# A change to a kernel

A Trainium2 kernel in Tile. Each change is traced through the code before it is run; then its result is given, and at the end why.

## The inputs

From the reference program:

~~~python
D_MODEL = 1024
BATCH = 1
SEQ = 2048
DEPTH = 1
DEC_BATCH = 8
DEC_SEQ = 8
PAST_LEN = 2048
PAGE_SIZE = 128
D_MIX = D_MODEL
A_WIDTH = D_MIX // 2
A_GROUPS = 4
A_GROUP_DIM = A_WIDTH // A_GROUPS
CHUNK = 128
B_WIDTH = D_MIX - A_WIDTH
B_HEADS = 8
B_HEAD_DIM = B_WIDTH // B_HEADS
ROT_DIM = B_HEAD_DIM // 4
ROPE_THETA = 500000.0
DILATED_CONFIGS = ((128, 1), (512, 4), (2048, 16))
WIN_MAX = 2048
MAX_DIL = 16
BAND = 128
EPS = 1e-6
IN_COLS = 3 * A_WIDTH + 4 * B_WIDTH
kernel_name = "hymba_gmlp_dilated_attn_step"
_drawn_inputs = setup_inputs
def setup_inputs(seed: int = 0) -> dict:
    key = jax.random.key(seed)
    ks = jax.random.split(key, 16)
    w_buf = min(WIN_MAX, PAST_LEN)
    nrm = jax.random.normal
    f32 = jnp.float32
    return {
        "x_prompt": nrm(ks[0], (BATCH, SEQ, D_MODEL), f32),
        "x_sample": nrm(ks[1], (DEC_BATCH, DEC_SEQ, D_MODEL), f32),
        "cache_k_win": nrm(ks[2], (DEC_BATCH, w_buf, B_HEADS, B_HEAD_DIM), f32),
        "cache_v_win": nrm(ks[3], (DEC_BATCH, w_buf, B_HEADS, B_HEAD_DIM), f32),
        "norm_g": 1.0 + 0.1 * nrm(ks[4], (D_MODEL,), f32),
        "w_in": nrm(ks[5], (D_MODEL, IN_COLS), f32) * D_MODEL ** -0.5,
        "ln_v_g": 1.0 + 0.1 * nrm(ks[6], (A_WIDTH,), f32),
        "ln_v_b": 0.1 * nrm(ks[7], (A_WIDTH,), f32),
        "w_spatial": 0.5 * nrm(ks[8], (A_GROUPS, CHUNK, CHUNK), f32) * CHUNK ** -0.5,
        "b_spatial": 1.0 + 0.1 * nrm(ks[9], (A_GROUPS, CHUNK), f32),
        "gn_a": 1.0 + 0.1 * nrm(ks[10], (A_WIDTH,), f32),
        "gn_b": 1.0 + 0.1 * nrm(ks[11], (B_WIDTH,), f32),
        "w_out": nrm(ks[12], (D_MIX, D_MODEL), f32) * D_MIX ** -0.5,
        "final_g": 1.0 + 0.1 * nrm(ks[13], (D_MODEL,), f32),
    }
def setup_inputs(seed=0):
    import zlib
    import numpy as np
    out = dict(_drawn_inputs(seed))
    spreads = {}
    factors = {}
    for name, (base, spread) in spreads.items():
        noise = np.random.default_rng([zlib.crc32(name.encode()), seed]).standard_normal(out[name].shape)
        drawn = base * np.exp(spread * noise) if base else spread * noise
        out[name] = __import__('jax').numpy.asarray(drawn.astype(out[name].dtype))
    for name, factor in factors.items():
        out[name] = (out[name] * factor).astype(out[name].dtype)
    return out
~~~

## The kernel

This version passes the check below. Parts that the changes do not touch are left out, as marked.

~~~python
import numpy as np
import concourse.bass as bass
import concourse.tile as tile
import concourse.bacc as bacc
from concourse import mybir
from concourse.bass_utils import run_bass_kernel_spmd
import concourse._compat as _compat
def _quiet(msg, *args, **kwargs):
    pass
_compat.warn_once_per_call_stack = _quiet
_compat.log.warn_once_per_call_stack = _quiet
dt = mybir.dt
# ... lines 13 to 16 left out
PSUM = bass.MemoryType.PSUM
DRAM = bass.MemoryType.DRAM
P = 128
D = 1024
S = 2048
NT = S // P
H = 8
E = 64
W = 512
DB = 8
T = 8
# ... lines 28 to 30 left out
GS = 0.7978845608028654
NEG = -1e30
LN1024 = 6.931471805599453
VW = 2 * E + 1
XB = 4
HB = 4
# ... lines 37 to 42 stand in the diff
QS = (1, 1, 0)
NG = 2
GL = 5
NE = -8
WPRI = 0
KB = 2
# ... lines 49 to 63 left out
class Filler:
# ... lines 65 to 69 left out
    def pull(self, cost):
        self.owed += cost * self.rate
        while self.owed > 0 and not self.done:
            try:
                self.owed -= next(self.gen)
# ... lines 75 to 78 left out
def kernel_body(tc, a):
    nc = tc.nc
    pe, act, dve, pool, sp = nc.tensor, nc.scalar, nc.vector, nc.gpsimd, nc.sync
    VQ, OQ, XQ = ((sp, act, pool)[i] for i in QS)
    cons = tc.alloc_tile_pool(name="cons", bufs=1)
    dram = tc.alloc_tile_pool(name="dram", bufs=1, space=DRAM)
    common = tc.alloc_tile_pool(name="common", bufs=3)
    wp = tc.alloc_tile_pool(name="wp", bufs=6)
    psP = tc.alloc_tile_pool(name="psP", bufs=2, space=PSUM)
    psT = tc.alloc_tile_pool(name="psT", bufs=2, space=PSUM)
    def const(pool_, name, shape, src, dtype=F32):
        t = pool_.tile(shape, dtype, name=name, bufs=1)
        sp.dma_start(t, src)
        return t
    ng = const(cons, "ng", [P, 8], a["ng"])
    powers = cons.tile([P, 2, 2], F32, name="powers")
    dve.memset(powers[:, 0], -0.5)
    dve.memset(powers[:, 1], 0.5)
    ones = cons.tile([P, P], F32, name="ones")
    dve.memset(ones, 1.0)
    ssa = cons.tile([P, NT + 1], F32, name="ssa")
    qsc = cons.tile([P, 3], F32, name="qsc")
    qsi = cons.tile([P, 5], F32, name="qsi")
    gc = cons.tile([P, 2], F32, name="gc")
# ... lines 103 to 110 left out
    vsd = dram.tile([64, W], F32, name="vsd")
    hd = dram.tile([S + 64, W], F32, name="hd")
    brd = dram.tile([12, S, 2 * (E + 2)], F32, name="brd")
    def rsqrt(out, src, n):
        pool.tensor_tensor(out, src, powers[:out.shape[0], 0, 0:n], op=ALU.pow)
    def keep(i, token):
# ... lines 117 to 131 stand in the diff
                sp.dma_start(raw, src[k * P:(k + 1) * P])
                junk = common.tile([P, W], BF16, name="junk", tag="junk", bufs=2)
                if k in dves:
                    dve.tensor_tensor_reduce(junk, raw, raw, 1.0, 0.0,
                                             op0=ALU.mult, op1=ALU.add, accum_out=gs[:, 0, k:k + 1])
                else:
                    act.activation(junk, raw, AF.Square, accum_out=gs[:, 0, k:k + 1])
                yield 0.0
            dve.tensor_tensor(gs[:, 1], gcol, gcol, op=ALU.mult)
            dve.tensor_tensor(gs[:, 0], gs[:, 0], gs[:, 1], op=ALU.mult)
            dve.tensor_reduce(sc[:, 2:3], gs[:, 0], axis=AX.X, op=ALU.add)
            ps = psT.tile([P, W], F32, name="ps_w", tag="T")
            pe.matmul(ps[:, 0:1], ones, sc[:, 2:3], start=True, stop=True)
            dve.tensor_scalar(sc[:, 3:4], ps[:, 0:1], 1e-30, None, op0=ALU.max)
            pool.tensor_tensor(sc[:, 4:5], sc[:, 3:4], powers[:, 1, 0:1], op=ALU.pow)
            dve.tensor_scalar(sc.bitcast(I32)[:, 1:2], sc.bitcast(I32)[:, 4:5], 0x7F800000, None,
                              op0=ALU.bitwise_and)
            dve.reciprocal(sc[:, 5:6], sc[:, 1:2])
            dve.tensor_scalar(gs[:, 1], gcol, sc[:, 5:6], WSC, op0=ALU.mult, op1=ALU.mult)
            dve.tensor_scalar(sc[:, 0:1], sc[:, 1:2], 1.0 / (WSC * XSC), None, op0=ALU.mult)
            lo = out[1] = pool_.tile([P, 8, W], F16, name=f"wl_{name}", tag="w")
            hi = out[0] = pool_.tile([P, 8, W], F16, name=f"wh_{name}", tag="w")
            for k in range(8):
                act.activation(hi[:, k], raws[k], AF.Copy, scale=gs[:, 1, k:k + 1])
                dve.scalar_tensor_tensor(lo[:, k], raws[k], gs[:, 1, k:k + 1], hi[:, k],
                                         op0=ALU.mult, op1=ALU.subtract)
                yield 0.0
        return out, steps()
    def load_xT(t):
        xt = []
        for g in range(2):
            if t < NT:
                x = ph1.tile([P, 4, P], F32, name="xt", tag="x", bufs=XB)
                sp.dma_start(x, a["xT"][t][:, 4 * g:4 * g + 4])
            else:
                x = ph1.tile([P, 4, 64], F32, name="xt", tag="x", bufs=XB)
                sp.dma_start(x, a["xsT"][:, 4 * g:4 * g + 4])
            xt.append(x)
        return xt
    def parts(xh, t):
        if t < NT:
            return [(xh[:, k], xh[:, 8 + k]) for k in range(8)]
        return [(xh[:, k], None) for k in range(8)]
    def load_parts(t):
        xh = common.tile([P, 16, P], F16, name="xh", tag="xh", bufs=HB)
        if t < NT:
            XQ.dma_start(xh, xd[t])
        else:
            sp.dma_start(xh[:, 0:8], xsd)
        return parts(xh, t)
    def split_half(xh, x, rb, t, g, e1, e2):
        c = slice(4 * g, 4 * g + 4)
        n = P if t < NT else 64
        e1.tensor_tensor(x, x, rb[:, None, 0:n].to_broadcast([P, 4, n]), op=ALU.mult)
        hi, lo = (xh[:, c], xh[:, 8 + 4 * g:12 + 4 * g]) if t < NT else (xh[:, c, 0:64], xh[:, c, 64:128])
        act.activation(hi, x, AF.Copy)
        e2.tensor_tensor(lo, x, hi, op=ALU.subtract)
        if g == 1:
            sp.dma_start(xd[t] if t < NT else xsd, xh if t < NT else xh[:, 0:8])
    def product(hT, w, out, step=4):
        hi, lo = w[:2]
        n = 0
        for k, (hh, hl) in enumerate(hT):
            ops = [(hh, hi), (hh, lo)] + ([(hl, hi)] if hl is not None else [])
# ... lines 196 to 209 stand in the diff
    c2 = tc.alloc_tile_pool(name="c2", bufs=1)
    mx_ = tc.alloc_tile_pool(name="mx", bufs=1)
    ph1 = tc.alloc_tile_pool(name="ph1", bufs=2)
    sam = tc.alloc_tile_pool(name="sam", bufs=2)
    samk = tc.alloc_tile_pool(name="samk", bufs=2, side="right")
    psA = tc.alloc_tile_pool(name="psA", bufs=1, space=PSUM)
    w_in = a["w_in"]
    def wring(k):
        tag, n = (("pr", 4), ("kt", 3), ("vr", 3))[k % 3]
# ... lines 219 to 225 stand in the diff
    def power_scale(i):
        dve.tensor_scalar(qsi[:, i:i + 1], WS[i][2][:, 1:2], 1.0 / 512.0, None, op0=ALU.mult)
        dve.reciprocal(qsc[:, i:i + 1], qsi[:, i:i + 1])
    def rope(qk, cos, sin, rows):
        v = qk.rearrange("p (n e) -> p n e", e=E)[:, :, 0:16]
        n = v.shape[1]
        ta = ph1.tile([P, 16, 16], F32, name="ropa", tag="ropa", bufs=1)
        tb = ph1.tile([P, 16, 16], F32, name="ropb", tag="ropb", bufs=1)
        dve.tensor_tensor(ta[:rows, :n], v, cos[:, None, :].to_broadcast([rows, n, 16]), op=ALU.mult)
        dve.tensor_tensor(tb[:rows, :n], v, sin[:, None, :].to_broadcast([rows, n, 16]), op=ALU.mult)
        dve.tensor_add(v[:, :, 0:8], ta[:rows, :n, 0:8], tb[:rows, :n, 8:16])
        dve.tensor_add(v[:, :, 8:16], ta[:rows, :n, 8:16], tb[:rows, :n, 0:8])
    def row_scale(t, x):
        n = P if t < NT else 64
        sq = [ph1.tile([P, 4, P], F32, name="sq", tag="sq") for _ in range(2)]
        for s_, x_ in zip(sq, x):
            act.activation(s_[:, :, :n], x_, AF.Square)
        a_, b_ = (s_[:, :, :n] for s_ in sq)
        pool.tensor_tensor(a_, a_, b_, op=ALU.add)
        dve.tensor_add(b_[:, 0:2], a_[:, 0:2], a_[:, 2:4])
        ps = psT.tile([P, W], F32, name="ps_r", tag="T")
        for k in range(2):
            keep(pe.matmul(ps[:n, 0:1], b_[:, k], ones[:, 0:1], start=(k == 0), stop=(k == 1)), "r")
# ... lines 249 to 254 stand in the diff
        pe.matmul(ps[:, 0:n], ones[:n], dg[:n, 0:n], start=True, stop=True)
# ... lines 256 to 272 stand in the diff
                rope(qk, srop[:, 0], srop[:, 1], rows)
                sp.dma_start((qsd, ksd)[i], qk)
                if i:
                    sp.dma_start(a["k_new"], qk)
                return
            rope(qk, ropc[:, t], rops[:, t], rows)
            if i:
                sp.dma_start(a["k_win"][t * P:(t + 1) * P], qk)
            return
        vt = VT[t] = ph1.tile([P, W], F32, name="vt", tag="vt")
        act.activation(vt[:rows], ps[:rows], AF.Copy, scale=rs)
        if t == NT:
            sp.dma_start(vsd, vt[:rows])
            sp.dma_start(a["v_new"], vt[:rows])
            return
        sp.dma_start(a["v_win"][t * P:(t + 1) * P], vt)
    def halves(t, i):
        if i < 2:
            qk = QK[t][:, i * W:(i + 1) * W]
            q3 = qk.rearrange("p (h e) -> p h e", h=H)
            s = qsc[:, i:i + 1]
            if i == 0:
                st = ph1.tile([P, H, P], F16, name="q16", tag="q16")
                act.activation(st[:, :, 0:E], q3, AF.Copy, scale=s)
                dve.scalar_tensor_tensor(st[:, :, E:P], q3, s, st[:, :, 0:E], op0=ALU.mult, op1=ALU.subtract)
                sp.dma_start(qd[t * P:(t + 1) * P].rearrange("s g c -> s (g c)"), st.rearrange("p h c -> p (h c)"))
            else:
                st = ph1.tile([P, H, 3, E], F16, name="k16", tag="k16", bufs=KB)
                act.activation(st[:, :, 0:3:2], q3[:, :, None, :].to_broadcast([P, H, 2, E]), AF.Copy, scale=s)
                dve.scalar_tensor_tensor(st[:, :, 1], q3, s, st[:, :, 0], op0=ALU.mult, op1=ALU.subtract)
                sp.dma_start(rearr(kd, t), st.rearrange("p h x c -> p (h x c)"))
            return
        r0 = t * P
        vt = VT[t]
        vs = ph1.tile([P, H, VW], F16, name="vs", tag="vs")
        v3 = vt.rearrange("p (h e) -> p h e", h=H)
        act.activation(vs[:, :, 0:E], v3, AF.Copy, scale=qsc[:, 2:3])
        dve.memset(vs[:, :, E:E + 1], 1.0)
        dve.scalar_tensor_tensor(vs[:, :, E + 1:VW], v3, qsc[:, 2:3], vs[:, :, 0:E],
                                 op0=ALU.mult, op1=ALU.subtract)
        sp.dma_start(vd[:, r0:r0 + P].rearrange("g s x -> s g x"), vs.rearrange("p (g h) x -> p g (h x)", g=4))
        sp.dma_start(vd1[r0:r0 + P].rearrange("(r a) g x -> a r (g x)", a=8), vs.rearrange("p h x -> p (h x)"))
# ... lines 315 to 326 left out
    def pull_sample(fill, c, lag):
        with tc.high_priority(offset=SPRI):
            fill.pull(c)
        behind.clear()
        if len(done) > lag:
            behind.append(done[-1 - lag])
    class Sample:
        def __init__(self, sam, samk, pso, prbufs, k0bufs, qbufs, vbufs):
            self.sam, self.samk, self.pso = sam, samk, pso
            self.prbufs, self.k0bufs, self.qbufs, self.vbufs = prbufs, k0bufs, qbufs, vbufs
            self.smask = const(sam, "smask", [64, 3 * P + 24], a["c_smask"])
            self.lt = sam.tile([P, 14, P], F32R, name="lt", bufs=1)
# ... lines 339 to 342 left out
        def kt(self, name):
            return (self.samk if name == "kt" else self.sam).tile([P, W], F32, name=name, tag=name, bufs=3)
        def pr(self):
            return self.samk.tile([P, W], F32, name="pr", tag="pr", bufs=self.prbufs)
        def setup(self):
            qt = self.sam.tile([64, W], F32, name="qt", tag="oe", bufs=1)
            sp.dma_start(qt, qsd)
            sn = self.sam.tile([64, H, T], F32, name="sn", tag="sn", bufs=1)
            late = []
            for j in range(T + 1):
                if j < T:
                    kb = self.kt("kt")
                    src = bass.AP(tensor=ksd.tensor, offset=ksd[j:j + 1, 0:1].offset,
# ... lines 356 to 365 left out
        def softmax(self, b, s):
            sam, smask = self.sam, self.smask
# ... lines 368 to 371 left out
            ps = psT.tile([64, 3 * P], F32, name="ps_s", tag="T")
# ... lines 373 to 411 left out
        def values(self, b):
            sam, lt = self.sam, self.lt
            po = self.pso.tile([P, W], F32, name="ps_o", tag="o", bufs=1)
            order = [(None, None, 13), (0, None, 0)] + [(1, r, 1 + r) for r in range(4)] + [
                (2, r, 5 + r) for r in range(T)]
            ops, vr = [], {}
            def load(u):
                rows = P if u else T
                vr[u] = self.kt("vr")
                src = cache_tile(cv, b, *order[u][:2]) if u else vsd[b * T:(b + 1) * T]
# ... lines 422 to 425 left out
            for u in range(14 + lag):
                if u < 14:
# ... lines 428 to 431 left out
                    vh = sam.tile([P, W], F32R, name="vh", tag="vh", bufs=self.vbufs)
                    vl = sam.tile([P, W], F32R, name="vl", tag="vl", bufs=self.vbufs)
# ... lines 434 to 445 left out
        def batches(self, bs, extra=iter(()), keys_done=int):
            sam = self.sam
# ... lines 448 to 456 left out
            def need(i):
# ... lines 458 to 460 left out
                if (b, r) not in qs:
                    q = qs[(b, r)] = self.samk.tile([P, 2, W], F32, name="qb", tag="qb", bufs=self.qbufs)
                    src = bass.AP(tensor=qsd.tensor, offset=qsd[b * T + r:b * T + r + 1, 0:1].offset,
# ... lines 464 to 467 left out
                        k = self.samk.tile([P, W], F32, name="k0", tag="k0", bufs=self.k0bufs)
# ... lines 469 to 473 left out
            for i in range(len(units) + 24):
                n = i % 24
                if i >= 12:
                    next(extra, None)
                if i < len(units):
                    b, br, r, j, key = units[i]
                    if n == 0:
                        s = sam.tile([P, 3, 64], F32, name="s", tag="s")
# ... lines 482 to 486 left out
                    late.append((s[:, br, t * H:(t + 1) * H], pr))
                if late and (len(late) > self.prbufs - 2 or i >= len(units)):
                    o, i_ = late.pop(0)
# ... lines 490 to 493 left out
                if prev is not None:
# ... lines 495 to 499 left out
                    if n > 6 and vals is not None:
                        if next(vals, 0) == 0:
                            vals = None
                yield 1300.0 if i < len(units) else TC
                if n == 23:
                    if vals is not None:
                        for _ in vals:
                            pass
                        vals = None
                    prev, pb = s, b
    def sample_out(sam, qbufs):
        o2 = sam.tile([64, 2, H, E], F32, name="o2", tag="qb", bufs=qbufs)
        dn = sam.tile([64, H], F32, name="dn", tag="dn", bufs=1)
        for b in range(DB):
            for x in range(2):
                src = bass.AP(tensor=od.tensor, offset=od[b, x * 64:x * 64 + 1, 0:1].offset,
                              ap=[[H * W, T], [W + E, H], [1, E]])
                sp.dma_start(o2[b * T:(b + 1) * T, x], src)
# ... lines 518 to 520 left out
        dve.tensor_tensor(o2[:, 0], o2[:, 0], dn[:, :, None].to_broadcast([64, H, E]), op=ALU.mult)
        return o2[:, 0].rearrange("p h e -> p (h e)")
    c2done = {}
    def mixer_consts():
        c2done["lng"] = const(c2, "lng", [P, W], a["ln_g"][None, :].to_broadcast([P, W]))
        c2done["lnb"] = const(c2, "lnb", [P, W], a["ln_b"][None, :].to_broadcast([P, W]))
        c2done["bsp"] = const(c2, "bsp", [P, 4], a["bs"])
        c2done["bss"] = const(c2, "bss", [64, 4], a["bss"])
        wt = c2.tile([P, 4, P], F32, name="wt")
        ws = mx_.tile([P, 4, P], F32, name="ws", tag="g", bufs=MXB)
        tril = mx_.tile([P, P], F32, name="tril", tag="va", bufs=MXB)
        sp.dma_start(tril, a["c_tril"])
        sp.dma_start(ws, a["wsT"])
        pool.tensor_tensor(wt, ws, tril[:, None, :].to_broadcast([P, 4, P]), op=ALU.mult)
        bd = c2.tile([64, 4, 64], F32, name="bd")
        b8 = mx_.tile([64, 4, T], F32, name="b8", tag="sc", bufs=2)
        sp.dma_start(b8, a["wsB"])
        bm = mx_.tile([64, DB, T], F32, name="bm", tag="u", bufs=MXB)
        sp.dma_start(bm, a["c_bdm"])
        for g in range(4):
            pool.tensor_tensor(bd[:, g].rearrange("p (b i) -> p b i", b=DB),
                               b8[:, g, None, :].to_broadcast([64, DB, T]), bm, op=ALU.mult)
        c2done["wt"], c2done["bd"] = wt, bd
    hT, xs = {}, {}
    def begin(t):
# ... lines 546 to 579 stand in the diff
    def chunk(t, i, hooks={}, halve=True):
        ps = psP.tile([P, W], F32, name="ps_p", tag="P")
        for m, c in enumerate(product(hT[t], WS[i], ps)):
            if fill is not None:
                pull_sample(fill, c, LAG1)
            if m in hooks:
                hooks[m]()
        after(t, i, ps)
        if t < NT and halve:
            halves(t, i)
    def prep(t):
        w_ = []
        if t >= NT:
            return [{}] * 3
        def h1():
            w_.extend(begin(t))
        def h2():
            split_half(w_[1], xs[t][0], w_[0], t, 0, *SPL)
        def h3():
            split_half(w_[1], xs[t][1], w_[0], t, 1, *SPL)
            if t + 1 < NT:
# ... lines 601 to 611 stand in the diff
        kq.append(tc.alloc_tile_pool(name="kq", bufs=1, side="right"))
    mk = [const(c2, "mk1", [P, 2 * P], a["c_mask1"], BF16), const(c2, "mk4", [P, 2 * P], a["c_mask4"], BF16),
# ... lines 614 to 620 stand in the diff
    t = NT - 2
    wva, va_s = load_weights(w_in[:, W:2 * W], ng, "va")
    wu, wu_s = load_weights(w_in[:, 0:W], ng, "u")
    for i in range(3):
        nw_s = (iter(()), va_s, wu_s)[i]
        def step():
            next(nw_s, None)
            next(nw_s, None)
            next(nw_s, None)
        for tt in (t, t + 1):
            chunk(tt, i, {m: step for m in range(1, 5)})
    fill.drain()
    behind.clear()
    done.clear()
    psA.release()
    sam.release()
    ph1.release()
    at = tc.alloc_tile_pool(name="at", bufs=2)
    psS = tc.alloc_tile_pool(name="psS", bufs=2, space=PSUM)
# ... lines 640 to 643 left out
    for i, w_ in enumerate((wva, wu)):
# ... lines 645 to 647 left out
    BR = ((1, [(c, c + 1, c + 2, c + 3) for c in range(0, 16, 4)]),
          (4, [tuple((s, c) for s in range(4)) for c in range(4)]),
          (16, [(r, r + 1, r + 2, r + 3) for r in range(0, 16, 4)]))
    class Pair:
        def __init__(self, p):
            self.p = p
            pool_ = at if p % 2 else kq[0]
            self.q = pool_.tile([P, 2, S], F16, name="q", tag="q", bufs=1)
            self.k = pool_.tile([P, 2, 2, S], F16, name="k", tag="k", bufs=1)
            for h in range(2):
                for x in range(2):
                    sp.dma_start_transpose(self.k[:, h, x:x + 1], kd[:, 2 * p + h, x * E:x * E + P])
            sp.dma_start_transpose(self.q, qd[:, p])
            self.k4 = self.k.rearrange("p h x (r a) -> p h x r a", r=16)
    class Group:
        def __init__(self, pair, bi, gi, prev):
            self.pair, self.bi, self.gi, self.prev = pair, bi, gi, prev
            self.d = BR[bi][0]
            self.grp = BR[bi][1][gi]
            p, d, grp = pair.p, self.d, self.grp
            vt = self.vt = at.tile([P, 4, 2, VW], F16, name="vt2", tag="vt2", bufs=3)
            src = vd[p]
# ... lines 670 to 673 left out
            elif d == 4:
                c = grp[0][1]
                VQ.dma_start(vt.rearrange("p s h x -> p (s h x)"),
                             src[c * W:(c + 1) * W].rearrange("(a k s) x -> k a (s x)", k=4, s=4))
            else:
                r = grp[0]
                VQ.dma_start(vt.rearrange("p s h x -> p s (h x)"),
                             src.rearrange("(a r) x -> a r x", r=16)[:, r:r + 4])
            self.ob = None
        def store(self):
# ... lines 684 to 688 left out
            elif d == 4:
# ... lines 690 to 696 left out
    class Sub:
        def __init__(self, g, sg):
            self.g, self.sg = g, sg
            self.units = []
            for bl in (2 * sg, 2 * sg + 1):
# ... lines 702 to 704 left out
                elif g.d == 4:
# ... lines 706 to 708 left out
                for j in range(2):
                    self.units.append((bl, j, prev))
            self.nb = [1 if self.units[2 * x][2] is None else 2 for x in range(2)]
            self.pts = {}
        def scores(self, x):
# ... lines 714 to 718 left out
            self.sms.append(sm)
            pool_, tag = (psS, "S") if x == 0 else (psT, "T")
            ps = pool_.tile([P, 2, 2 * P], F32, name="ps_s2", tag=tag)
            k4 = g.pair.k4
            outs = []
            for y in range(2):
                u = 2 * x + y
                bl, j, prev = self.units[u]
                n = P if prev is None else 2 * P
                q = g.pair.q[:, j]
                if g.d == 16:
                    r = g.grp[bl]
                    q = q[:, r::16]
                    kv = [k4[:, j, i, r] for i in range(2)]
                else:
                    if g.d == 1:
                        c = g.grp[bl]
                        q = q[:, c * P:(c + 1) * P]
                        lo = 8 * c if prev is None else 8 * c - 8
                        kv = [k4[:, j, i, :, lo:8 * c + 8] for i in range(2)]
                    else:
                        s, c = g.grp[bl]
                        q = q[:, c * W + s:(c + 1) * W:4]
                        lo = 32 * c if prev is None else 32 * c - 32
                        kv = [k4[:, j, i, s::4, lo:32 * c + 32] for i in range(2)]
                    if prev is not None:
# ... lines 745 to 753 stand in the diff
                m = m[:, m.shape[1] - n:]
                dve.tensor_tensor_reduce(sm[:, y].rearrange("p b k -> p (b k)")[:, 0:n], out, m, qsi[:, 3:4], -3e38,
# ... lines 756 to 762 stand in the diff
                act.activation(sv, sv, AF.Exp, bias=self.st[:, 4 + u:5 + u], scale=1.0)
        def halves(self, x):
            nb = self.nb[x]
            n = 2 * nb
            p16 = at.tile([P, 8, P], F16, name="p16", tag="p16", bufs=PB)
            pT = at.tile([P, 8, P], F16, name="pT", tag="pT", bufs=PTB)
            sv = self.sms[x][:, :, 0:nb]
            hi, lo = (p16[:, i * n:(i + 1) * n].rearrange("p (u b) k -> p u b k", b=nb) for i in range(2))
            act.activation(hi, sv, AF.Copy)
            (pool, dve)[x in DVELO].tensor_tensor(lo, sv, hi, op=ALU.subtract)
            sp.dma_start_transpose(pT[:, 0:2 * n], p16[:, 0:2 * n].rearrange("p n k -> p (n k)"))
            for y in range(2):
                for b in range(nb):
                    i = y * nb + b
                    self.pts[(2 * x + y, b)] = (pT[:, i], pT[:, i + n])
        def values(self):
            g = self.g
            po = psO.tile([P, 4, E + 1], F32, name="ps_o2", tag="O")
            for u in range(4):
                bl, j, prev = self.units[u]
                keys = [(g.vt, bl)] if prev is None else [prev, (g.vt, bl)]
                for b, (vv, vi) in enumerate(keys):
                    hi, lo = self.pts[(u, b)]
                    last = b == len(keys) - 1
                    keep(pe.matmul(po[:, u, 0:E + 1], hi, vv[:, vi, j, 0:E + 1], start=(b == 0), stop=False), "o")
                    keep(pe.matmul(po[:, u, 0:E], hi, vv[:, vi, j, E + 1:VW], start=False, stop=False), "o")
                    keep(pe.matmul(po[:, u, 0:E + 1], lo, vv[:, vi, j, 0:E + 1], start=False, stop=last), "o")
            if g.ob is None:
# ... lines 791 to 796 left out
    def gelu2(ps, rows, i, name):
        g = mx_.tile([P, W], F32, name=name, tag=name, bufs=MXB)
        act.activation(g[:rows], ps[:rows], AF.Square, scale=w[i][2][:rows, 0:1])
        dve.scalar_tensor_tensor(g[:rows], g[:rows], 1.0 / GC, ps[:rows], op0=ALU.add, op1=ALU.mult)
        act.activation(g[:rows], g[:rows], AF.Tanh, scale=mc[:rows, i:i + 1])
        dve.scalar_tensor_tensor(g[:rows], g[:rows], 1.0, ps[:rows], op0=ALU.add, op1=ALU.mult)
        return g
    w = [wva, wu]
    wo = []
    def late(steps, n):
        with tc.high_priority(offset=WPRI):
            for _ in range(n):
                next(steps, None)
# ... lines 810 to 835 stand in the diff
            dve.bn_aggr(mv, st[:rows])
# ... lines 837 to 843 stand in the diff
            dve.tensor_scalar(va[:rows], va[:rows], mv[:, 0:1], rv, op0=ALU.subtract, op1=ALU.mult)
            pool.tensor_tensor(va[:rows], va[:rows], c2done["lng"][:rows], op=ALU.mult)
# ... lines 846 to 860 stand in the diff
            pm = psP.tile([P, W], F32, name="ps_m", tag="P")
            if t == NT:
                sp.dma_start(a["sgu_v"], va[:rows])
            lw, bias = (c2done["wt"], c2done["bsp"]) if t < NT else (c2done["bd"], c2done["bss"])
            for i in range(4):
                pe.matmul(pm[:rows, i * P:(i + 1) * P], lw[:, i], va[:rows, i * P:(i + 1) * P],
                          start=True, stop=True)
            yield 4 * MM
            for i in range(4):
                c = slice(i * P, (i + 1) * P)
                dve.scalar_tensor_tensor(u[:rows, c], pm[:rows, c], bias[:rows, i:i + 1], u[:rows, c],
                                         op0=ALU.add, op1=ALU.mult)
# ... lines 873 to 878 stand in the diff
            self.rows = P if t < NT else 64
        def parts(self):
            self.h = load_parts(self.t)
        def load(self):
            t, rows = self.t, self.rows
            self.xn = p3.tile([P, D], F32, name="xn", tag="xn")
            sp.dma_start(self.xn[:rows], a["x"][t * P:(t + 1) * P] if t < NT else a["xs"])
# ... lines 886 to 896 left out
        def gate(self, pool_, bufs):
            t, rows = self.t, self.rows
            pg = psP.tile([P, W], F32, name="ps_p", tag="P")
            yield from product(self.h, w[3], pg)
            if t == NT:
                pg = fold(pg, common, "stg")
            g = self.g = pool_.tile([P, W], F32, name="g3", tag="g3", bufs=bufs)
            act.activation(g[:rows], pg[:rows], AF.Tanh, scale=gc[:rows, 0:1])
            dve.scalar_tensor_tensor(g[:rows], g[:rows], 1.0, pg[:rows], op0=ALU.add, op1=ALU.mult)
        def mix(self):
# ... lines 907 to 917 left out
            ss = sc[:rows, 2:4]
            act.activation(g[:rows], cb, AF.Square, accum_out=sc[:rows, 3:4])
            dve.tensor_copy(sc[:rows, 2:3], ssa[:rows, t:t + 1])
            dve.tensor_scalar(ss, ss, 1.0 / (W * XSC * XSC), EPS / (XSC * XSC), op0=ALU.mult, op1=ALU.add)
            rsqrt(sc[:rows, 4:6], ss, 2)
            for i in range(2):
                c = slice(i * W, (i + 1) * W)
                dve.tensor_scalar(cat[:rows, c], cat[:rows, c], sc[:rows, 4 + i:5 + i], None, op0=ALU.mult)
        def transpose(self):
            rows = self.rows
            self.cT = []
            for g in range(2):
                hh = p3.tile([P, 4, P], F16, name="ch", tag="ch", bufs=CB)
                hl = p3.tile([P, 4, P], F16, name="cl", tag="cl", bufs=CB)
                ps = psT.tile([P, 4, P], F32, name="ps_t", tag="T")
                for k in range(4):
                    pe.transpose(ps[:, k, :rows], self.cat[:rows, g * W + k * P:g * W + (k + 1) * P],
                                 ident[:rows, :rows])
                act.activation(hh[:, :, :rows], ps[:, :, :rows], AF.Copy)
                dve.tensor_sub(hl[:, :, :rows], ps[:, :, :rows], hh[:, :, :rows])
                self.cT += [(hh[:, k, :rows], hl[:, k, :rows]) for k in range(4)]
        def out(self, i):
            rows = self.rows
            c = slice(i * W, (i + 1) * W)
            ps = psY.tile([P, W], F32, name="ps_y", tag="Y")
            yield from product(self.cT, wo[i][0], ps[:rows])
            dve.scalar_tensor_tensor(self.xn[:rows, c], ps[:rows], wo[i][0][2][:rows, 0:1], self.xn[:rows, c],
# ... lines 945 to 954 left out
    def gates():
        dve.tensor_scalar(gc[:, 0:1], w[3][2][:, 0:1], 0.5, None, op0=ALU.mult)
        dve.tensor_tensor(gc[:, 1:2], gc[:, 0:1], qsi[:, 2:3], op=ALU.mult)
        fins[0].parts()
        for n in range(NG):
            fins[n + 1].parts()
            yield from fins[n].gate(wg[0], NG)
    def work():
# ... lines 963 to 981 stand in the diff
    Q = []
    gb_s = None
    for i in range(-2, NS + VL):
        Q.append(next(it, None))
        s1 = Q[i + 1] if 0 <= i + 1 < len(Q) else None
        s0 = Q[i] if 0 <= i < len(Q) else None
        sv = Q[i - VL] if 0 <= i - VL < len(Q) else None
        if s1 is not None:
            for x in range(2):
                s1.scores(x)
            if s1.g.pair.p == 3 and not wg:
                kq[0].release()
                wg.append(tc.alloc_tile_pool(name="wg", bufs=2, side="right"))
                ww, gb_s = load_weights(w_in[:, 6 * W:7 * W], ng, "gb", None, (), wg[0])
                w.append(ww)
        if gb_s is not None:
            next(gb_s, None)
            next(gb_s, None)
        fill.pull(per)
        for x in range(2):
            if s1 is not None:
                s1.exps(x)
            if s0 is not None:
                s0.halves(x)
            if x == 1 and sv is not None:
# ... lines 1007 to 1012 left out
    mx_.release()
# ... lines 1014 to 1016 left out
    psY = tc.alloc_tile_pool(name="psY", bufs=2, space=PSUM)
    psB = tc.alloc_tile_pool(name="psB", bufs=1, space=PSUM)
    fg = const(p3, "fg", [P, D], a["final_g"][None, :].to_broadcast([P, D]))
    smp = Sample(sam3, sam3, psB, 3, 1, 2, 2)
    def merge(bt):
# ... lines 1022 to 1026 left out
        dve.tensor_tensor(f, m, mm[:, None, :].to_broadcast([P, 3, H]), op=ALU.subtract)
# ... lines 1028 to 1032 left out
        dve.tensor_tensor(f, f, mm[:, None, :].to_broadcast([P, 3, H]), op=ALU.mult)
        o = [bt[:, i, :, 0:E] for i in range(3)]
        for i, eng in ((0, pool), (1, dve), (2, pool)):
            eng.tensor_tensor(o[i], o[i], f[:, i, :, None].to_broadcast([P, H, E]), op=ALU.mult)
# ... lines 1037 to 1040 left out
    def run(gen):
# ... lines 1042 to 1045 left out
    def next_gate():
        f = next(ahead, None)
        if f is not None:
            if f.t < NT:
                fins[f.t + 1].parts()
            run(f.gate(p3, GL + 1))
    fins[0].load()
    fins[0].branches()
    fins[1].load()
# ... lines 1055 to 1060 left out
    for n, f in enumerate(fins):
# ... lines 1062 to 1123 left out
def _layout(v):
    c = np.ascontiguousarray
    xp, xs = v["x_prompt"].reshape(S, D), v["x_sample"].reshape(DB * T, D)
# ... lines 1127 to 1151 left out
    for n, shape, _ in _OUTS:
# ... lines 1153 to 1156 left out
    return tuple(np.asarray(r.results[0][n]).reshape(s) for n, _, s in _OUTS)
~~~

## The check

Each version is built for the chip and then run in the instruction-level simulator with its race detector on. The run must end, and the outputs must be finite and agree with the reference within bounds. A version can fail by a data race, a semaphore race, a deadlock, NaN or inf, wrong values, a read of memory that it has not written, or a refusal by the build. The simulator fills memory that was never written with NaN and refuses most reads of bytes that still belong to an earlier tile. Tile gives a tile its slot at its first write; tiles of one tag take their slots in the order in which the code first writes them, while other ready work may be reordered; a deadlock over slots is found when the kernel is built. The race detector takes semaphore waits and drains, with what follows from them, as order. Queue order serves between TensorE's matmuls and transposes, except in the row-tile case below; on another engine it does not order a compute instruction's write after an earlier compute instruction's read, whatever the distance. It also counts as data races, when nothing orders them, two engines on one PSUM bank and 32-partition quadrant, reads included; two matmuls from different row tiles of one tiling mode into one bank and quadrant; and two Pool instructions in which different Q7 cores both read or both write the same 16 partitions, the cores being counted from each operand's start partition. A wait on an engine's compute instruction covers its earlier compute instructions. Most reads of SBUF or PSUM bytes last written under another tensor's name are refused, padding included.

## Change 1, to the kernel above

~~~diff
--- before.py
+++ after.py
@@ -37,6 +37,8 @@
 CB = 2
 PF = 3
 XSC = 1024.0
+PFIRST = 1
+PNEXT = (1, 0)
 WSC = 16384.0
 MXB = 2
 SPRI = 0
@@ -117,15 +119,16 @@
         tc.stamp_issue_order_token(i.ins, token)
         tc_last[0] = i.ins
     tc_last = [None]
+    tc_prod = [None]
     behind = []
     AFTER = mybir.DependencyInfo(mybir.DependencyClass.NoSync, mybir.DependencyReason.DATA)
     MM = 216.0
-    def load_weights(src, gcol, name, ring=None, dves=(), pool_=wp):
+    def load_weights(src, gcol, name, ring=None, dves=(), pool_=wp, out_raws=None):
         sc = cons.tile([P, 6], F32, name=f"ws_{name}")
         gs = cons.tile([P, 2, 8], F32, name=f"wg_{name}")
         out = [None, None, sc]
+        raws = out_raws if out_raws is not None else []
         def steps():
-            raws = []
             for k in range(8):
                 raw = ring(k) if ring else common.tile([P, W], F32, name="raw", tag="stg", bufs=8)
                 raws.append(raw)
@@ -196,14 +199,15 @@
             for i, (l, r) in enumerate(ops):
                 ii = pe.matmul(out, l, r[:, k], start=(k == 0 and i == 0), stop=(k == 7 and i == len(ops) - 1))
                 if behind:
-                    tc.add_manual_dep(ii.ins, behind.pop().name, AFTER, reason="mixer products spread over the attention")
+                    tc.add_manual_dep(ii.ins, behind.pop().name, AFTER, reason="products spread over the sample attention")
+                tc_prod[0] = ii.ins
                 n += 1
                 if n == step:
                     yield n * MM
                     n = 0
         yield n * MM
     def fold(ps, pool_, tag):
-        z = pool_.tile([64, W], F32, name="z", tag=tag, bufs=8 if tag == "stg" else 2)
+        z = pool_.tile([64, W], F32, name="z", tag=tag, bufs={"stg": 8, "g": MXB}.get(tag, 2))
         act.activation(z, ps[64:128], AF.Copy)
         dve.tensor_add(z, ps[0:64], z)
         return z
@@ -219,7 +223,8 @@
         return (sam if tag == "vr" else samk).tile([P, W], F32, name="raw", tag=tag, bufs=n)
     x0 = load_xT(NT)
     ident = const(cons, "ident", [P, P], a["c_ident"])
-    wq, wq_s = load_weights(w_in[:, 3 * W:4 * W], ng, "q", None, (1, 3, 5, 7))
+    wq_raw = []
+    wq, wq_s = load_weights(w_in[:, 3 * W:4 * W], ng, "q", None, (1, 3, 5, 7), out_raws=wq_raw)
     wk, wk_s = load_weights(w_in[:, 4 * W:5 * W], ng, "k", wring, (1, 3, 5, 7))
     wv, wv_s = load_weights(w_in[:, 5 * W:6 * W], ng, "v", None, (1, 3, 5, 7))
     WS = {0: wq, 1: wk, 2: wv}
@@ -249,6 +254,9 @@
         ss = ph1.tile([P, 2], F32, name="ss", tag="ss")
         dve.tensor_scalar(ss[:n, 0:1], ps[:n, 0:1], 1.0 / (D * XSC * XSC), EPS / (XSC * XSC), op0=ALU.mult, op1=ALU.add)
         rsqrt(ss[:n, 1:2], ss[:n, 0:1], 1)
+        if t in (0, NT):
+            rstd[t] = cons.tile([P, 1], F32, name=f"rstd{t}")[:n]
+            dve.tensor_scalar(rstd[t], ss[:n, 1:2], 1.0 / XSC, None, op0=ALU.mult)
         dg = ph1.tile([P, P], F32, name="dg", tag="dg")
         dve.tensor_scalar(dg[:n, 0:n], ident[:n, 0:n], ss[:n, 1:2], None, op0=ALU.mult)
         ps = psT.tile([P, W], F32, name="ps_d", tag="T")
@@ -256,17 +264,20 @@
         rb = ph1.tile([P, P], F32, name="rb", tag="rb")
         act.activation(rb[:, 0:n], ps[:, 0:n], AF.Copy)
         return rb
-    QK, VT = {}, {}
+    QK, VT, rstd = {}, {}, {}
     def rearr(dst, t):
         return dst.rearrange("(r a) h c -> a r (h c)", r=16)[8 * t:8 * t + 8]
-    def after(t, i, ps):
+    def after(t, i, ps, rs=None):
         rows = P if t < NT else 64
-        rs = WS[i][2][:rows, 0:1]
-        if t == NT:
+        if rs is None:
+            rs = WS[i][2][:rows, 0:1]
+        elif t == NT:
+            ps = ps[:rows]
+        if t == NT and i:
             ps = fold(ps, ph1, "vt")
         if i < 2:
             if i == 0:
-                QK[t] = ph1.tile([P, 2 * W], F32, name="qk", tag="qk")
+                QK[t] = ph1.tile([P, 2 * W], F32, name="qk", tag="qk", bufs=3)
             qk = QK[t][:rows, i * W:(i + 1) * W]
             act.activation(qk, ps[:rows], AF.Copy, scale=rs)
             if t == NT:
@@ -546,34 +557,47 @@
         xh = common.tile([P, 16, P], F16, name="xh", tag="xh", bufs=HB)
         hT[t] = parts(xh, t)
         return row_scale(t, xs[t]), xh
+    def direct(t):
+        n = P if t < NT else 64
+        xg = []
+        for g in range(2):
+            x = sam.tile([P, 4, P], F32, name="xg", tag=("vh", "vl")[g], bufs=2)
+            c = slice(4 * g, 4 * g + 4)
+            DENG[t < NT].tensor_tensor(x[:, :, 0:n], xs[t][g], ng[:, c, None].to_broadcast([P, 4, n]), op=ALU.mult)
+            xg.append(x)
+        ps = psP.tile([P, W], F32, name="ps_p", tag="P")
+        for k in range(8):
+            pe.matmul(ps[:n], xg[k // 4][:, k % 4, 0:n], wq_raw[k], start=(k == 0), stop=(k == 7))
+        return ps
+    DENG = (dve, pool)
     xs[NT] = x0
     for _ in range(8):
         next(wq_s)
-    rb, xh = begin(NT)
-    for g in range(2):
-        split_half(xh, x0[g], rb, NT, g, dve, dve)
+    psd = {NT: direct(NT)}
+    xs[0] = load_xT(0)
+    rbh = {NT: begin(NT)}
+    psd[0] = direct(0)
     for _ in wq_s:
         pass
-    xs[0] = load_xT(0)
-    rb, xh = begin(0)
-    for g in range(2):
-        split_half(xh, xs[0][g], rb, 0, g, pool, pool)
-    for _ in range(8):
-        next(wk_s)
-    for _ in range(8):
-        next(wv_s)
-    for _ in wk_s:
-        pass
+    rbh[0] = begin(0)
     gn = const(cons, "gn", [P, 8], a["gn"])
     srop = const(ph1, "srop", [64, 2, 16], a["c_srop"])
     ropc = const(ph1, "ropc", [P, NT, 16], a["c_ropc"])
     rops = const(ph1, "rops", [P, NT, 16], a["c_rops"])
+    for t in (NT, 0):
+        after(t, 0, psd[t], rstd[t])
+    xs[1] = load_xT(1)
+    rbh[1] = begin(1)
+    for t in (1, NT, 0):
+        rb, xh = rbh[t]
+        for g in range(2):
+            split_half(xh, xs[t][g], rb, t, g, *((pool, pool) if t < NT else (dve, dve)))
+    for _ in range(8):
+        next(wk_s)
+    for _ in wk_s:
+        pass
     for _ in wv_s:
         pass
-    xs[1] = load_xT(1)
-    rb, xh = begin(1)
-    for g in range(2):
-        split_half(xh, xs[1][g], rb, 1, g, pool, pool)
     xs[2] = load_xT(2)
     smp = Sample(sam, samk, psA, 4, 1, 2, 2)
     fill = None
@@ -601,11 +625,16 @@
                 xs[t + 1] = load_xT(t + 1)
         return [{1: h1}, {1: h2}, {3: h3}]
     SPL = (pool, dve)
-    hk = prep(2)
+    hk, hn = prep(2), prep(3)
     for i in range(3):
         power_scale(i)
+        if i == 0:
+            halves(0, 0)
+            chunk(1, 0, hk[0])
+            continue
         chunk(NT, i)
-        chunk(0, i, hk[i])
+        chunk(0, i, hk[1] if i == 1 else hn[0])
+        chunk(1, i, hk[2] if i == 1 else {**hn[1], **hn[2]})
     kq = []
     def keys_done():
         samk.release()
@@ -614,7 +643,7 @@
           const(c2, "mk16", [P, P], a["c_mask16"], BF16)]
     mixer_consts()
     fill = Filler(smp.batches(range(NB1), smp.setup(), keys_done), RATE1)
-    for t in range(1, NT - 2):
+    for t in range(2, NT - 2):
         hk = prep(t + 2)
         for i in range(3):
             chunk(t, i, hk[i])
@@ -745,9 +774,11 @@
                         kv = [k.rearrange("p r (b a) -> p b r a", b=2) for k in kv]
                 out = ps[:, y, 0:n]
                 outs.append((out, n))
-                keep(pe.matmul(out, q, kv[0], start=True, stop=False), "s")
+                ii = pe.matmul(out, q, kv[0], start=True, stop=False)
+                keep(ii, "s")
+                if first_score:
+                    tc.add_manual_dep(ii.ins, first_score.pop().name, AFTER, reason="products run while the keys load")
                 keep(pe.matmul(out, q, kv[1], start=False, stop=True), "s")
-            mark = tc_last[0]
             for y, (out, n) in enumerate(outs):
                 u = 2 * x + y
                 m = mk[g.bi]
@@ -756,7 +787,6 @@
                                          op0=ALU.add, op1=ALU.max, accum_out=self.st[:, u:u + 1])
             dve.tensor_scalar(self.st[:, 4 + 2 * x:6 + 2 * x], self.st[:, 2 * x:2 * x + 2], -1.0, LN1024,
                               op0=ALU.mult, op1=ALU.add)
-            return mark
         def exps(self, x):
             for u in (2 * x, 2 * x + 1):
                 sv = self.sms[x][:, u % 2, 0:self.nb[x]]
@@ -810,26 +840,21 @@
     def mixer_all():
         yield from ()
         order = [NT] + list(range(NT))
-        h = load_parts(order[0])
+        hs = {0: load_parts(order[0]), 1: load_parts(order[1])}
         ww, steps = load_weights(w_in[:, 2 * W:3 * W], ng, "ga")
-        for c in steps:
-            yield 0.0
         w.append(ww)
         rh, ruh = mc[:, 4:5], mc[:, 5:6]
-        dve.tensor_scalar(rh, ww[2][:, 0:1], 0.5, None, op0=ALU.mult)
-        dve.tensor_scalar(ruh, wu[2][:, 0:1], rh, 0.5, op0=ALU.mult, op1=ALU.mult)
-        hn = load_parts(order[1])
-        wo.extend(load_weights(a["w_out"][:, i * W:(i + 1) * W], gn, f"o{i}") for i in range(2))
-        for n, t in enumerate(order):
-            rows = P if t < NT else 64
+        last = len(order) - 1
+        def prod(n, i):
+            ps = psP.tile([P, W], F32, name="ps_p", tag="P")
+            yield from product(hs[n], w[i], ps)
+            return fold(ps, mx_, "g") if order[n] == NT else ps
+        def front(n):
+            rows = P if order[n] < NT else 64
             sc = mx_.tile([P, 12], F32, name="sc", tag="sc", bufs=2)
-            if n == len(order) - 1:
+            if n == last:
                 late(wo[0][1], 8)
-            def prod(i):
-                ps = psP.tile([P, W], F32, name="ps_p", tag="P")
-                yield from product(h, w[i], ps)
-                return fold(ps, common, "stg") if t == NT else ps
-            va = gelu2((yield from prod(0)), rows, 0, "va")
+            va = gelu2((yield from prod(n, 0)), rows, 0, "va")
             st = mx_.tile([P, 6], F32, name="bst", tag="bst")
             dve.bn_stats(st[:rows], va[:rows])
             mv, tmp, rv = sc[:rows, 4:6], sc[:rows, 6:7], sc[:rows, 7:8]
@@ -837,7 +862,7 @@
             dve.tensor_scalar(tmp, mv[:, 1:2], mc[:rows, 3:4], EPS, op0=ALU.mult, op1=ALU.add)
             rsqrt(rv, tmp, 1)
             yield 0.0
-            u_ = prod(1)
+            u_ = prod(n, 1)
             for k in range(3):
                 yield next(u_)
             dve.tensor_tensor(rv, rv, mc[:rows, 2:3], op=ALU.mult)
@@ -846,15 +871,17 @@
             pool.tensor_tensor(va[:rows], va[:rows], c2done["lnb"][:rows], op=ALU.add)
             pu = yield from u_
             u = gelu2(pu, rows, 1, "u")
-            if n == len(order) - 1:
+            if n == last:
                 late(wo[0][1], 9)
-            pg = yield from prod(2)
-            if n == len(order) - 1:
+            return va, u
+        def back(n, va, u):
+            t = order[n]
+            rows = P if t < NT else 64
+            pg = yield from prod(n, 2)
+            if n == last:
                 late(wo[1][1], 17)
-            if n + 1 < len(order):
-                h = hn
-            if n + 2 < len(order):
-                hn = load_parts(order[n + 2])
+            if n + 2 <= last:
+                hs[n + 2] = load_parts(order[n + 2])
             g = mx_.tile([P, W], F32, name="g", tag="g", bufs=MXB)
             act.activation(g[:rows], pg[:rows], AF.Tanh, scale=rh[:rows])
             dve.scalar_tensor_tensor(g[:rows], g[:rows], 1.0, pg[:rows], op0=ALU.add, op1=ALU.mult)
@@ -873,6 +900,20 @@
             dve.scalar_tensor_tensor(u[:rows], u[:rows], ruh[:rows], g[:rows], op0=ALU.mult, op1=ALU.mult)
             act.activation(g[:rows], u[:rows], AF.Square, accum_out=ssa[:rows, t:t + 1])
             XQ.dma_start(hd[t * P:t * P + rows], u[:rows])
+        for _ in range(8):
+            next(steps)
+        first = []
+        for n in range(2):
+            first.append((yield from front(n)))
+        for _ in steps:
+            yield 0.0
+        dve.tensor_scalar(rh, ww[2][:, 0:1], 0.5, None, op0=ALU.mult)
+        dve.tensor_scalar(ruh, wu[2][:, 0:1], rh, 0.5, op0=ALU.mult, op1=ALU.mult)
+        wo.extend(load_weights(a["w_out"][:, i * W:(i + 1) * W], gn, f"o{i}") for i in range(2))
+        for n in range(2):
+            yield from back(n, *first[n])
+        for n in range(2, last + 1):
+            yield from back(n, *(yield from front(n)))
     class Fin:
         def __init__(self, t):
             self.t = t
@@ -963,19 +1004,23 @@
         yield from mixer_all()
         yield from gates()
     fill = Filler(work())
+    if PFIRST:
+        pairs = {0: Pair(0)}
     fill.pull(PRE)
-    pairs = {0: Pair(0)}
+    if not PFIRST:
+        pairs = {0: Pair(0)}
     def all_subs():
         for p in range(4):
             for n, bi in enumerate((0, 1, 2) if p < 3 else (2, 1, 0)):
                 prev = None
                 for gi in range(4):
                     g = Group(pairs[p], bi, gi, prev)
-                    if n == 0 and gi == 1 and p < 3:
+                    if (n, gi) == PNEXT and p < 3:
                         pairs[p + 1] = Pair(p + 1)
                     for sg in range(2):
                         yield Sub(g, sg)
                     prev = g
+    first_score = [tc_prod[0]]
     it = all_subs()
     NS = 96
     per = ((76 * NT + 52 + 24 * NG) * MM - PRE) / (NS - NE) / 3
~~~

### Trace

1. The hunks in order.
 - Constants `PFIRST`, `PNEXT` are added.
 - `load_weights` can hand out its `raws` list (pool `common`, tag "stg", 8 slots); `tc_prod` records the last product matmul.
 - `fold` takes `bufs` MXB for tag "g".
 - `row_scale` keeps `rstd` for tiles NT and 0 in `cons`.
 - `after` accepts a row scale; "qk" goes to 3 slots.
 - `direct` multiplies fp32 x by raw wq, using tags "vh"/"vl" and psP.
 - The opening is reordered: load 0 and 1, `begin` of NT, 0 and 1, then `split_half` for `(1, NT, 0)`. Tags "x", "rb" and "xh" are touched.
 - The chunk order of the first tiles changes, and the main loop starts at 2.
 - `scores` gets one manual dependency and loses `mark`.
 - `mixer_all` splits into `front` and `back`.
 - `Pair(0)` may come before `fill.pull(PRE)`; the next pair is made at `(n, gi) == (1, 0)`.

2. `direct` operands. Stationary `xg[k // 4][:, k % 4, 0:n]` is fp32 [128, n], moving `wq_raw[k]` is fp32 [128, 512], and the output `ps[:n]` is one 2 KiB bank, which the Trainium skill's PSUM page gives as the limit for one matmul. At the first call, eight `next(wq_s)` have appended eight raws and written them by DMA. Both calls precede wv's raws, so the "stg" slots still carry wq. For NT only columns 0:64 of x are written and only those are read. The bytes are all written under their own names.

3. `direct` scaling. `ss[:,1]` is (mean/XSC² + EPS/XSC²)^-0.5 = XSC·rstd, and `1.0 / XSC` removes the factor. Raw weights need only `ng`, which is applied to x in the layout that `gs[:, 1, k:k+1]` uses. `after(t, 0, psd[t], rstd[t])` multiplies once. For NT, `if t == NT and i` skips the fold at i = 0, right because `ps[:64]` holds whole sums. The values agree.

4. Does `direct` see x before it is overwritten? `split_half` does `e1.tensor_tensor(x, x, rb...)` in place. `direct(NT)` and `direct(0)` stand before all splits, and `row_scale` does too; Tile orders that write after those reads. Closed.

5. Slots of tag "x" in the opening. `load_xT` uses `tag="x", bufs=XB` with XB = 4, and each tile takes two. `x0 = load_xT(NT)` takes two, `xs[0] = load_xT(0)` the other two. `xs[1] = load_xT(1)` needs two released. The first release in code order is x0's, which depends on every accessor of x0: `direct(NT)`, `row_scale(NT)` and `split_half(..., NT, ...)`. The split's last access is `e2.tensor_tensor(lo, x, hi, ...)`, written later in the code than the load. The old code split NT before loading 0 and split 0 before loading 1, so its loads never waited on a later line.

6. Does that alone stop the build? The load of tile 1 may wait while other ready work proceeds. `split_half` of NT needs x0, `rb` of NT, and a slot for its `xh`. If it can be issued ahead, x0's slots come free. The question becomes whether anything holds NT's split behind tile 1.

7. Tag "xh", `common`, `bufs=HB` = 4. `begin` only calls `tile()`; the first write is `act.activation(hi, x, AF.Copy)` inside `split_half`. The loop is `for t in (1, NT, 0)`. So the code's first writes of the tag are in the order xh(1), xh(NT), xh(0). There are free slots, three tiles against four, but tiles of one tag are first written in code order, so xh(NT) is not first written before xh(1).

8. Following the chain with those numbers:
 - xh(1)'s first write reads x of tile 1 after `x * rb`, so it needs `load_xT(1)` to have run.
 - `load_xT(1)` needs a pair of "x" slots, from x0 or xs[0].
 - x0 is released only after NT's `lo` subtraction, which reads `hi` in xh(NT), whose first write must follow xh(1)'s.
 - xs[0] is released only after tile 0's split, whose xh(0) is first written after both.
 Each way returns to xh(1). One free "x" slot would not help, and none is free: 2 + 2 = 4.

9. The same test on "rb" in ph1, whose default is 2 slots. `begin(NT)` and `begin(0)` fill both. `begin(1)` makes a third, written by `act.activation(rb[:, 0:n], ps...)`, and it must wait for rb(NT) or rb(0), whose last readers are the splits of NT and 0. Those splits are held by xh order behind split(1), which reads rb(1). This is a second cycle through the same loop order, independent of XB.

10. Could the multiply in NT's split release something early? `e1.tensor_tensor(x, x, rb...)` on DVE does not write xh, so rb(NT) may be fully read and released before xh(NT). That corrects step 9: rb(1) can get a slot once both NT multiplies have run, so "rb" need not close a cycle. x0 remains: its later readers `act.activation(hi, x)` and the subtraction both need xh(NT). The cycle of step 8 stands.

11. Remaining places. "qk" with 3 slots holds NT, 0 and 1, the three tiles live together. psP's two slots carry `direct(NT)` and `direct(0)`, emptied by `after` before any chunk product. Hooks: xs[3] is loaded by `hk[2]` in `chunk(1, 1)`, and `hn[0]` in `chunk(0, 2)` reads it afterwards.

12. `mixer_all`. Two `va` and two `u` live across both fronts match MXB = 2. The ga raws occupy all eight "stg" slots through the fronts, and `fold(..., mx_, "g")` avoids that tag. `ww`, `rh` and `ruh` are finished before `back` reads them. `first_score` pops one TensorE product issued earlier on the same queue, so that dependency points backward. The pool sums cannot be formed from the printed lines.

13. Weighing. No unwritten read or unordered pair appeared in steps 2 to 4, 11 and 12. The reordered opening asks for tile 1's x while tiles NT and 0 hold all four slots, and it writes xh(1) first, so neither holder can be finished. This is met on every schedule that keeps tag order, at build time. The forecast is a deadlock over slots. The remaining doubt is whether the free "xh" slots let NT go first.

Verdict before the run: it deadlocks (chance of passing: 12 in 100).

### Result

The version deadlocked.

~~~text
DeadlockException: Deadlock detected!
Tile xt_286 (needed by I-287, InstDMACopy from kernel.py::168) is waiting for a slot of tag 'x' of pool 'ph1' (bufs=4); all of that tag's slots are held by xt_112, xt_114, xt_173, xt_175.
Tile kt_804 (needed by I-805, InstDMACopy from kernel.py::482) is waiting for a slot of tag 'kt' (without tag= or offset=, a tile's tag is its name) of pool 'samk' (bufs=3); all of that tag's slots are held by raw_334, raw_346, raw_358.
Tile k0_1299 (needed by I-1300, InstDMACopy from kernel.py::482) is waiting for a slot of tag 'k0' (without tag= or offset=, a tile's tag is its name) of pool 'samk' (bufs=1); all of that tag's slots are held by k0_802.
Tile qb_1015 (needed by I-1016, InstDMACopy from kernel.py::476) is waiting for a slot of tag 'qb' (without tag= or offset=, a tile's tag is its name) of pool 'samk' (bufs=2); all of that tag's slots are held by qb_800, qb_887.
Tile raw_3589 (needed by I-3590, InstDMACopy from kernel.py::135) is waiting for a slot of tag 'stg' of pool 'common' (bufs=8); all of that tag's slots are held by raw_391, raw_395, raw_399, raw_403, raw_407, raw_411, raw_415, raw_419.
If the tiles on a line above must be live at the same time, raise bufs= for their tag or give some of them another tag.
  line 1199, in kernel: with tile.TileContext(nc, **SCHED) as tc:
~~~

## Trying a fix

Step 8 found this fault: xt_286, the load of tile 1, waits on tag 'x' (bufs=4), held by xt_112, xt_114 (NT) and xt_173, xt_175 (tile 0). NT's split must come first in `for t in (1, NT, 0)`; tile 1 can still precede tile 0.

~~~diff
--- before.py
+++ after.py
@@ -589,5 +589,5 @@
     xs[1] = load_xT(1)
     rbh[1] = begin(1)
-    for t in (1, NT, 0):
+    for t in (NT, 1, 0):
         rb, xh = rbh[t]
         for g in range(2):
~~~

NT's first write of tag "xh" no longer follows tile 1's, so its split finishes and releases two "x" slots, exactly what tile 1 needs; tile 0 keeps the other two until its own split. No slot or byte is added. The "kt", "k0", "qb" and "stg" waits look downstream. The remaining risk is a second fault behind this one, in the split mixer, the key loads or the left-out lines; the printed counts there seem to fit. Chance of passing: 77 in 100.

The patched version passed the check.

The run confirms that the order NT, 1, 0 removes the deadlock for the check, and that no second fault or lack of space was behind it; the patched version was not run on a chip. The patch cures the fault. "NT's split must come first" is too strong: tile 0 first, or x0 in another tag, would by the same reasoning also break the cycle. It gives up splitting tile 1 first, so tile 1's load waits for NT's split.

## Why change 1 failed

The deciding rule, stated with the task, is that tiles of one tag are first written in code order; free "xh" slots do not help. Before the change each tile was split before the next tile's load was written, so no load waited on a later line.

The other lines of the message are likely downstream. `begin(1)` writes `ps_r` and `ps_d` in tag "T" before wk's `ps_w`, so wk's and wv's raws stay in their slots.

On a chip. The build stops while the instructions are being ordered, so no program exists and nothing reaches a chip.

The trace in hindsight. The trace's forecast was right, and step 8 decided it. Step 9 is false in "a second cycle through the same loop order, independent of XB": the two DVE multiplies of NT are the only readers of rb(NT) and neither touches xh(NT), so both can run before xh(NT) is written and that "rb" slot can come free. Step 10 already corrects this, and the message names no "rb" slot. The doubt left in step 13, whether free "xh" slots let NT go first, is settled by the deadlock in the way step 7 says. Step 12 leaves the pool sums unformed; the patched version, which adds no tile and no slot, passed, so they fit.

To carry over. When prefetch loads are moved ahead of the code that consumes earlier tiles of the same tag, count the slots held at each load. Then check whether an instruction that must run before a release depends on the tile being loaded, directly or because it first-writes a tag whose earlier first write in the code needs that tile.
